# A change to a kernel

A Trainium2 kernel in raw Bass. Each change is traced through the code before it is run; then its result is given, and at the end why.

## The inputs

From the reference program:

~~~python
D_MODEL = 1024
BATCH = 1
SEQ = 512
DEPTH = 2
DEC_BATCH = 8
DEC_SEQ = 8
PAST_LEN = 2048
PAGE_SIZE = 128
N_META = 16
MLA_HEADS = 8
MLA_Q_RANK = 256
MLA_KV_RANK = 128
MLA_NOPE = 64
MLA_ROPE = 32
MLA_V = 64
MLA_SCALE = (MLA_NOPE + MLA_ROPE) ** -0.5
ROPE_THETA = 10000.0
Q_BLOCK = 128
GLA_HEADS = 4
GLA_DK = 32
GLA_DV = 64
GLA_GATE_RANK = 16
GLA_TAU = 16.0
ML_HEADS = 4
ML_DH = 64
ML_WIDTH = ML_HEADS * ML_DH
CONV_W = 4
CHUNK = 64
MIX_WIDTH = MLA_HEADS * MLA_V + GLA_HEADS * GLA_DV + ML_WIDTH
N_EXPERTS = 16
N_GROUPS = 4
E_PER_GROUP = N_EXPERTS // N_GROUPS
TOP_K = 2
D_EXPERT = 256
ALPHA = (2 * DEPTH) ** 0.25
BETA = (8 * DEPTH) ** -0.25
LN_EPS = 1e-5
RMS_EPS = 1e-6
IN_SIZES = (MLA_Q_RANK, MLA_KV_RANK, MLA_ROPE,
            GLA_HEADS * GLA_DK, GLA_HEADS * GLA_DK, GLA_HEADS * GLA_DV, GLA_GATE_RANK, GLA_HEADS * GLA_DV,
            ML_WIDTH, ML_WIDTH, ML_HEADS, ML_HEADS, ML_WIDTH)
D_IN = sum(IN_SIZES)
~~~

The reference program's inputs, by name, type and shape:

~~~text
x_prompt: float32 [1, 512, 1024]
x_sample: float32 [8, 8, 1024]
cache_kv_latent: float32 [2, 160, 128, 128]
cache_k_rope: float32 [2, 160, 128, 32]
state_gla: float32 [2, 8, 4, 32, 64]
state_mlstm_C: float32 [2, 8, 4, 64, 64]
state_mlstm_n: float32 [2, 8, 4, 64]
state_mlstm_m: float32 [2, 8, 4]
state_mlstm_conv: float32 [2, 8, 3, 256]
page_table: int32 [8, 16]
meta_tokens: float32 [16, 1024]
ln_in_g: float32 [1024]
ln_in_b: float32 [1024]
w_in: float32 [2, 1024, 1976]
mla_q_norm: float32 [2, 256]
mla_w_uq: float32 [2, 256, 768]
mla_kv_norm: float32 [2, 128]
mla_w_ukv: float32 [2, 128, 1024]
gla_w_a: float32 [2, 16, 128]
gla_b_a: float32 [2, 128]
gla_norm: float32 [2, 64]
ml_conv_w: float32 [2, 4, 256]
ml_conv_b: float32 [2, 256]
ml_w_q: float32 [2, 4, 64, 64]
ml_w_k: float32 [2, 4, 64, 64]
ml_b_i: float32 [2, 4]
ml_b_f: float32 [2, 4]
ml_norm: float32 [2, 256]
ml_skip: float32 [2, 256]
w_out: float32 [2, 1024, 1024]
ln1_g: float32 [2, 1024]
ln1_b: float32 [2, 1024]
ln2_g: float32 [2, 1024]
ln2_b: float32 [2, 1024]
router_w: float32 [1024, 16]
router_bias: float32 [16]
moe_w_gate: float32 [2, 16, 1024, 256]
moe_w_up: float32 [2, 16, 1024, 256]
moe_w_down: float32 [2, 16, 256, 1024]
~~~

## The kernel

This version passes the check below. Parts that the changes do not touch are left out, as marked.

~~~python
from contextlib import ExitStack
import numpy as np
import concourse.bass as bass
from concourse import mybir
F32 = mybir.dt.float32
I32 = mybir.dt.int32
BF16 = mybir.dt.bfloat16
ALU = mybir.AluOpType
ACT = mybir.ActivationFunctionType
AX = mybir.AxisListType
P = 128
D = 1024
KD = D // P
DEPTH = 2
# ... lines 15 to 17 left out
T = TP + NSEQ * TS
HALF = T // 2
TT = -(-T // P)
LAST = T - (TT - 1) * P
# ... lines 22 to 37 left out
E = 16
F = 256
ALPHA = float((2 * DEPTH) ** 0.25)
# ... lines 41 to 48 left out
SH = [slice(0, HALF), slice(HALF, T)]
COL = dict(cq=0, ckv=256, kr=384, gq=416, gk=544, gv=672, ga=928, gr=944, mu=1200, mv=1456, mi=1712, mo=1720)
CHUNKS = [("mu", 0), ("mu", 1), ("gq", 0), ("gk", 0), ("gv", 0), ("gv", 1), ("mv", 0), ("mv", 1),
          ("gr", 0), ("gr", 1), ("mo", 0), ("mo", 1), ("cq", 0), ("cq", 1), ("ckv", 0)]
# ... lines 53 to 58 stand in the diff
VROW, _n = {}, 0
for _k, _w in VEC:
    VROW[_k] = _n
    _n += DEPTH * _w
# ... lines 63 to 66 left out
def shape_constants():
# ... lines 68 to 73 left out
        full = np.zeros((P, a.shape[1]), f)
# ... lines 75 to 79 left out
    put("ones", np.ones((P, P)))
# ... lines 81 to 119 left out
def build(nc, I, O, at, ncols):
    with ExitStack() as ctx:
        def sb(name, shape, dt=F32):
            return ctx.enter_context(nc.sbuf_tensor(name, shape, dt))[tuple(slice(None) for _ in shape)]
        sems = {}
        def S(name):
            if name not in sems:
                sems[name] = ctx.enter_context(nc.semaphore(name))
            return sems[name]
        const = sb("const", [P, ncols])
        def cst(name, rows=P):
            a, w = at[name]
            return const[0:rows, a:a + w]
        ident, ones, block = cst("ident"), cst("ones"), cst("block")
# ... lines 134 to 142 left out
        routerw = sb("routerw", [P, KD, E])
        rbias = sb("rbias", [P, E])
        xT = sb("xT", [P, KD, T])
        zT = sb("zT", [P, KD, T])
        mix = sb("mix", [P, KD, T])
        wslot = sb("wslot", [P, NSLOT, KD, P])
        lnr = sb("lnr", [P, T])
        OVN = 28900
        over = sb("over", [P, OVN])
        ps = ctx.enter_context(nc.psum_tensor("ps", [P, 8, 512], F32))
        def col(name, l, k=0):
            r = VROW[name] + (l * VW[name] if name in VW else 0) + k
            return vec[:, r:r + 1]
# ... lines 156 to 158 left out
            def get(self, *dims):
                w = int(np.prod(dims))
                v = over[:, self.n:self.n + w]
                self.n += w
                assert self.n <= OVN, self.n
                if len(dims) == 2:
                    v = v.rearrange("p (a b) -> p a b", b=dims[1])
                elif len(dims) == 3:
                    v = v.rearrange("p (a b c) -> p a b c", b=dims[1], c=dims[2])
                elif len(dims) == 4:
                    v = v.rearrange("p (a b c d) -> p a b c d", b=dims[1], c=dims[2], d=dims[3])
                return v
        zflat = zT.rearrange("p a b -> p (a b)")
        mflat = mix.rearrange("p a b -> p (a b)")
        def tok(t, rows=P, cols=slice(0, D)):
            v = zflat[0:rows, t * D:(t + 1) * D] if t < 4 else mflat[0:rows, 0:D]
            return v[:, cols]
        def rows_of(t):
            return P if t < TT - 1 else LAST
# ... lines 178 to 242 left out
        qra = over[:, pq0:pq0 + 2 * T].rearrange("p (a b) -> p a b", b=T)
# ... lines 244 to 250 left out
        qrb = over[:, att.n - 2 * T:att.n].rearrange("p (a b) -> p a b", b=T)
        kgs = [kg0, zT.rearrange("p a b -> p (a b)")[:, 0:2 * KEYS_ROW * LAT].rearrange("p (s k) -> p s k", s=2)]
# ... lines 253 to 261 left out
        kro = lnr
        kT = kTr.get(2, PAST)
        assert kTr.n <= pq0
        krT = vt.rearrange("p a b -> p (a b)")[:, 0:2 * 512].rearrange("p (s k) -> p s k", s=2)
# ... lines 266 to 273 stand in the diff
        yt = moe.get(2, D)
        lnrow = moe.get(2, D)
        lists = Area(0)
        lists.n = moe.n - 2 * D - 2 * D
# ... lines 278 to 282 left out
        assert lists.n <= moe.n - 2 * D
        hot = xgT.rearrange("p a k n -> p (a k n)")[:, 0:2 * TT * P].rearrange("p (x t n) -> p x t n", x=2, t=TT)
        yg = over[:, 0:2 * TT * D].rearrange("p (a b) -> p a b", b=D)
        assert 2 * TT * D <= 2 * KD * 2 * F + 2 * 2 * D
        sc, sel, r3, r4 = (moe.get(TT, E) for _ in range(4))
        r12 = moe.get(2, TT, E)
        gs, gf, gn = (moe.get(TT, 4) for _ in range(3))
        gmax = moe.get(TT)
        gate = moe.get(2, TT)
        slotf = moe.get(2, TT)
# ... lines 293 to 298 stand in the diff
        bnst = sb("bnst", [P, TT, 2, 6])
        bnag = sb("bnag", [P, TT, 2])
        rstd = sb("rstd", [P, TT])
        shift = sb("shift", [P, TT])
        x_rows = nc.dram_tensor("x_rows", [T, D], F32, kind="Internal").ap()
        y_rows = nc.dram_tensor("y_rows", [NTILE * P, D], F32, kind="Internal").ap()
        def projection(j):
            name, part = CHUNKS[j]
            return dict(cq=cq, gv=gv, gr=gr, mv=mv, mo=mo)[name][:, part, :] if name not in ("ckv", "gq", "gk") \
                else dict(ckv=ckv, gq=gq, gk=gk)[name]
        def late_halves(c):
            n = 2 * (len(CHUNKS) - EARLY)
# ... lines 311 to 317 left out
        rel_sem = {"A": S("released_by_scalar"), "D": S("released_by_vector")}
        filled = S("bank_filled")
        def full(eng, key):
            eng.wait_ge(filled, index[key] + 1)
        def bank(key):
            return ps[:, index[key] % 8, :]
        def rel(ins, key, who):
            assert plan[index[key]] == who, key
            ins.then_inc(rel_sem[who], 1)
# ... lines 327 to 329 left out
            eng.drain().then_inc(S("stage_ended"), 1)
            eng.wait_ge(S("stage_ended"), 5 * barriers[name])
        def fetches(l, e):
# ... lines 333 to 339 stand in the diff
            mm = nc.tensor.matmul
            waited = {}
            def wait(name, v):
                pe.wait_ge(S(name), v)
# ... lines 344 to 349 left out
            def group(key, consumer):
                g = len(plan)
                plan.append(consumer)
                index[key] = g
                if g >= 8:
                    released(g - 8)
                return ps[:, g % 8, :]
            def drained(key):
                released(index[key])
            def done(ins):
# ... lines 360 to 377 stand in the diff
            done(tr(b[:, 0:P], vecrows[:, :], P))
            def to_features(n):
                wait("rows_normed", n + 1)
                wait("odd_rows_normed", n + 1)
                for k in range(KD):
                    for x in range(2):
                        b = group(("xin", n, k, x), "DA"[k % 2])
                        for t in ((0, 1, 2, 3), (4,))[x]:
                            q = rows_of(t)
                            i = tr(b[:, (t % 4) * P:(t % 4) * P + q], tok(t, q, slice(k * P, (k + 1) * P)), q)
                        done(i)
            to_features(0)
            for l in range(DEPTH):
                barrier(pe, "pe")
                def project(j, h):
                    u = wseq(l, "in", j)
                    wait(f"wslot{u % NSLOT}", 16 * (u // NSLOT + 1))
                    b = group(("in", l, j, h), "DA"[h] if CHUNKS[j][0] != "mu" else "A")
                    for k in range(KD):
                        i = mm(b[:, 0:HALF], wslot[:, u % NSLOT, k, :], xT[:, k, SH[h]], start=(k == 0), stop=(k == KD - 1))
                    done(i)
                    wlast[u] = ("in", l, j, 1)
                wait("state_rows_loaded", 32 * (l + 1))
                b = group(("stin", l), "D")
                for c in range(2):
                    i = tr(b[:, c * 32:(c + 1) * 32], srow[0:32, c * P:(c + 1) * P], 32)
# ... lines 404 to 415 left out
                drained(("small", l, 1))
# ... lines 417 to 441 left out
                drained(("in", l, EARLY - 1, 0))
                drained(("in", l, EARLY - 1, 1))
# ... lines 444 to 446 left out
                for c in range(NCH + 1):
# ... lines 448 to 475 left out
                    drained(("gtok", l, c))
                    drained(("ga_s", l, c))
# ... lines 478 to 506 left out
                    drained(("vtok", l, c))
                    drained(("qk", l, c))
# ... lines 509 to 524 left out
                    drained(("ktok", l, c))
# ... lines 526 to 611 left out
                drained(("wukT", l, 1))
                drained(("q", l, 3, 0))
                drained(("q", l, 3, 1))
# ... lines 615 to 620 left out
                drained(("kn", l, 3, 0))
                drained(("kn", l, 3, 1))
# ... lines 623 to 676 left out
                def mixed(u):
                    j, i_ = UNITS[u]
                    sl = u % 2
                    drained(("pp", l, u))
# ... lines 681 to 688 left out
                    drained(("pt", l, u, 0))
                    drained(("pt", l, u, 1))
# ... lines 691 to 697 left out
                drained(("vt", l, 4))
# ... lines 699 to 707 left out
                def scores_of(p_):
                    for s in range(2):
                        drained(("kT", l, p_, s, 3))
                        drained(("kT", l, p_, s, 2))
                        drained(("krT", l, p_, s))
# ... lines 713 to 738 left out
                def latents_of(p_):
                    drained(("psT", l, p_, 4))
                    drained(("psT", l, p_, 3))
# ... lines 742 to 752 left out
                def latents_turned(p_):
                    wait("so_scaled", l * (NSEQ // 2) + p_ + 1)
                    b = group(("oT", l, p_), "A")
                    done(tr(b[:, 0:P], osb, P))
                drained(("qlat", l))
# ... lines 758 to 768 left out
                drained(("oT", l, NSEQ // 2 - 1))
                b = group(("omla", l), "D")
                oh = oS.rearrange("p (s h t) -> p s h t", s=NSEQ, h=H)
                for hd in range(H):
                    i = mm(b[64 * (hd % 2):64 * (hd % 2) + 64, (hd // 2) * NS:(hd // 2 + 1) * NS], wukv[:, 512 + hd * MV:512 + (hd + 1) * MV], oh[:, :, hd, :],
                           start=True, stop=True)
# ... lines 775 to 805 stand in the diff
                mm(b[:, 4 * E:TT * E], cst("before")[0:LAST, :], r4[0:LAST, 4, :], start=False, stop=False)
                mm(b[:, TT * E:(TT + 1) * E], ones, r4[:, 0, :], start=False, stop=False)
                mm(b[:, E:TT * E], ones, r4[:, 0:1, :].to_broadcast([P, 4, E]), start=False, stop=False)
                for t in range(1, 4):
                    mm(b[:, (t + 1) * E:(TT + 1) * E], ones, r4[:, t:t + 1, :].to_broadcast([P, TT - t, E]), start=False, stop=False)
                done(mm(b[:, TT * E:(TT + 1) * E], ones[0:LAST, :], r4[0:LAST, 4, :], start=False, stop=True))
                wait("rows_hot", l + 1)
                b = group(("tokens", l), "D")
                for t in range(TT):
                    r = rows_of(t)
# ... lines 816 to 818 left out
                def turn(e):
                    wait(f"x_fetched{e % 3}", 16 * fetches(l, e))
                    for x in range(2):
                        b = group(("xg", l, e, x), "A")
                        for k in range(4):
                            i = tr(b[:, k * P:(k + 1) * P], xg[:, e % 3, (4 * x + k) * P:(4 * x + k + 1) * P], P)
                        done(i)
                def up(e):
                    wait(f"wgu{e % 2}", 32 * ((l * E + e) // 2 + 1))
                    for x in range(2):
                        drained(("xg", l, e, x))
# ... lines 830 to 839 left out
                def down(e):
                    wait(f"wdn{e % 2}", 16 * ((l * E + e) // 2 + 1))
                    drained(("hT", l, e))
# ... lines 843 to 858 left out
                def overflow(k, count):
                    with pe.If(count > k):
# ... lines 861 to 870 left out
                        for f in range(2):
                            i = tr(ps[:, 3, f * P:(f + 1) * P], hh[:, 0, f * P:(f + 1) * P], P)
# ... lines 873 to 882 left out
                if l + 1 < DEPTH:
# ... lines 884 to 888 left out
        def _(act):
            f_ = nc.scalar.activation
            def sig(ins, name, k=1):
                ins.then_inc(S(name), k)
            def log_of(key, out, scale, eps):
                full(act, key)
                rel(f_(out, bank(key)[:, 0:HALF], ACT.Ln, bias=eps, scale=scale), key, "A")
            def copy(key, dst, src, scale=None):
                full(act, key)
                if scale is None:
# ... lines 899 to 916 stand in the diff
                act.wait_ge(S("rows_var"), n + 1)
                f_(rstd, bnag[:, :, 1], ACT.Ln, bias=cst("epsln"))
                act.drain()
                sig(f_(rstd, rstd, ACT.Exp, scale=-0.5), "rows_root")
# ... lines 921 to 923 left out
                for t in range(1, TT, 2):
                    q = rows_of(t)
                    f_(tok(t, q), tok(t, q), ACT.Identity, bias=shift[0:q, t:t + 1], scale=rstd[0:q, t:t + 1])
                act.drain().then_inc(S("odd_rows_normed"), 1)
            def to_features(n, g, b, l):
                for k in range(1, KD, 2):
                    for x in range(2):
                        key = ("xin", n, k, x)
                        full(act, key)
                        q = slice(0, 512) if x == 0 else slice(512, T)
                        rel(f_(xT[:, k, q], bank(key)[:, 0:q.stop - q.start], ACT.Identity, bias=col(b, l, k), scale=col(g, l, k)), key, "A")
            root_of_rows(0)
            to_features(0, "ln_in_g", "ln_in_b", 0)
            for l in range(DEPTH):
                barrier(act, "act")
                for part in range(2):
                    copy(("in", l, part, 0), mup[:, part, CONV - 1:CONV - 1 + HALF], bank(("in", l, part, 0))[:, 0:HALF])
                    b = bank(("in", l, part, 1))
                    full(act, ("in", l, part, 1))
# ... lines 943 to 994 left out
                for c in range(NCH + 1):
# ... lines 996 to 1014 left out
                    if c == 3:
                        f_(mix[:, 4:6, :], gr, ACT.Exp, scale=-1.0).then_inc(S("gr_exp"), 1)
                    if c == 5:
                        f_(mo, mo, ACT.Exp, scale=-1.0).then_inc(S("mo_exp"), 1)
                act.drain().then_inc(S("chunks_out"), 1)
                act.wait_ge(filled, index[("nd", l, NCH)] + 1)
                f_(qm[:, 0:2, :], og, ACT.Square).then_inc(S("gla_sq"), 1)
# ... lines 1022 to 1112 left out
                def exps_of(p_):
                    act.wait_ge(S("ps_max"), l * (NSEQ // 2) + p_ + 1)
                    for q in range(5):
# ... lines 1116 to 1118 left out
                        i = f_(psm[:, q * 512:q * 512 + w], bank(key)[:, 0:w], ACT.Exp, bias=nmx[:, 0:1],
                               accum_out=sums[:, q:q + 1])
                        rel(i, key, "A")
# ... lines 1122 to 1124 left out
                for p_ in range(NSEQ // 2):
                    if p_ + 1 < NSEQ // 2:
                        keys_turned(p_ + 1)
                    for q in (1, 3):
                        copy(("psT", l, p_, q), psT[:, q * 512:(q + 1) * 512], bank(("psT", l, p_, q)))
                    if p_ + 1 < NSEQ // 2:
# ... lines 1131 to 1150 stand in the diff
                def gate_exp(e):
                    full(act, ("up", l, e))
                    if l * E + e >= 2:
                        act.wait_ge(S("h_done"), l * E + e - 1)
                    sig(f_(eh[:, e % 2, :], bank(("up", l, e))[:, 0:F], ACT.Exp, scale=-1.0), "hg_exp")
# ... lines 1156 to 1175 left out
                def overflow(k, count):
                    with act.If(count > k):
# ... lines 1178 to 1181 left out
                        f_(eh[:, 0, :], ps[:, 2, 0:F], ACT.Exp, scale=-1.0).then_inc(S(f"over_exp_{l}"), 1)
# ... lines 1183 to 1191 left out
                root_of_rows(l + 1, l + 1 < DEPTH)
                if l + 1 < DEPTH:
# ... lines 1194 to 1196 left out
        def _(dve):
            v = nc.vector
            tt, ts_, stt = v.tensor_tensor, v.tensor_scalar, v.scalar_tensor_tensor
            def sig(name):
                dve.drain().then_inc(S(name), 1)
# ... lines 1202 to 1219 stand in the diff
                v.reciprocal(x, x)
                dve.drain()
            def row_sums(t):
                q = rows_of(t)
                for x in range(2):
                    v.bn_stats(bnst[0:q, t, x, :], tok(t, q, slice(512 * x, 512 * x + 512)))
            def variances():
                dve.drain()
                for t in range(TT):
                    q = rows_of(t)
                    v.bn_aggr(bnag[0:q, t, :], bnst[0:q, t, :, :])
                sig("rows_var")
            def norm_rows(n):
                variances()
                dve.wait_ge(S("rows_root"), n + 1)
                stt(shift, bnag[:, :, 0], -1.0, rstd, ALU.mult, ALU.mult)
                sig("rows_shift")
                for t in range(0, TT, 2):
                    q = rows_of(t)
                    ts_(tok(t, q), tok(t, q), bnag[0:q, t, 0:1], rstd[0:q, t:t + 1], ALU.subtract, ALU.mult)
# ... lines 1240 to 1258 left out
            for l in range(DEPTH):
# ... lines 1260 to 1568 left out
                for p_ in range(NSEQ // 2):
# ... lines 1570 to 1574 left out
                    v.reciprocal(rs[:, 0:1], sums[:, 5:6])
# ... lines 1576 to 1579 left out
                    full(dve, key)
                    rel(ts_(osb, bank(key)[:, 0:LAT], rs[:, 0:1], None, ALU.mult), key, "D")
                    sig("so_scaled")
                    if p_ + 1 < NSEQ // 2:
# ... lines 1584 to 1597 stand in the diff
                dve.drain()
                se = sel.rearrange("p t (g e) -> p t g e", e=4)
                tt(pairs[:, :, :, 0:2], se[:, :, :, 0:4:2], se[:, :, :, 1:4:2], ALU.add)
                tt(pairs[:, :, :, 2:4], se[:, :, :, 0:2], se[:, :, :, 2:4], ALU.add)
# ... lines 1602 to 1606 left out
                other = sg4.unsqueeze(2).to_broadcast([P, 4 * TT, 4, 4])
                own = sg4.unsqueeze(3).to_broadcast([P, 4 * TT, 4, 4])
# ... lines 1609 to 1613 left out
                tt(gf, gs, gmax.unsqueeze(2).to_broadcast([P, TT, 4]), ALU.is_equal)
                tt(ties.rearrange("p g a b -> p g (a b)"), ties.rearrange("p g a b -> p g (a b)"),
                   cst("earlier4").unsqueeze(1).to_broadcast([P, 4 * TT, 16]), ALU.mult)
                dve.drain()
                v.tensor_tensor_scan(gn.rearrange("p t g -> p (t g)"), cst("reset4"), gf.rearrange("p t g -> p (t g)"), 0.0, ALU.mult, ALU.add)
                tt(beats, beats, ties, ALU.max)
                dve.drain()
                stt(gf, gn, 1.0, gf, ALU.is_equal, ALU.mult)
# ... lines 1622 to 1662 left out
                tt(in_tile, reach[:, :, :, 0:NTILE], reach[:, :, :, 1:NTILE + 1], ALU.subtract)
                dve.drain()
                stt(row12, row12, -float(P), slotf, ALU.mult, ALU.add)
                dve.drain()
                for t in range(TT):
                    for x in range(2):
                        ts_(hot[:, x, t, :], cst("iota"), row12[:, x, t:t + 1], cst("token")[:, t:t + 1], ALU.is_equal, ALU.mult)
# ... lines 1670 to 1673 left out
                rel(v.tensor_copy(fetch, bank(key)[:, 0:NTILE]), key, "D")
                sig("tokens_listed")
                for x in range(2):
                    tt(prod[:, x], r12[:, x], sc, ALU.mult)
                tt(tcmp, ovi.unsqueeze(1).to_broadcast([P, NOVER, E]), cst("iota")[:, 0:NOVER].unsqueeze(2).to_broadcast([P, NOVER, E]), ALU.is_le)
# ... lines 1679 to 1682 left out
                tt(gmax, gate[:, 0, :], gate[:, 1, :], ALU.add)
                ts_(dyn[:, 0:NOVER], tef[:, 0:NOVER], float(E - 1), None, ALU.min)
                v.tensor_copy(dyn[:, NOVER:NOVER + 1], ovi[:, E - 1:E])
                sig("overflow_known")
# ... lines 1687 to 1693 stand in the diff
                def gated(e_h, hg, hu, out):
                    ts_(e_h, e_h, 1.0, None, ALU.add)
                    dve.drain()
                    v.reciprocal(e_h, e_h)
# ... lines 1698 to 1701 left out
                def hidden(e):
# ... lines 1703 to 1705 left out
                    rel(gated(eh[:, e % 2, :], b[:, 0:F], b[:, F:2 * F], hh[:, e % 2, :]), key, "D")
# ... lines 1707 to 1749 left out
        def _(pool):
# ... lines 1751 to 1754 left out
            for l in range(DEPTH):
# ... lines 1756 to 1794 left out
                g.tensor_copy(kh[64:96, :, :], kro[64:96, 0:TP].unsqueeze(1).to_broadcast([ROPE, H, TP]))
                pool.drain().then_inc(S("keys_spread"), 1)
                for p_ in range(NSEQ // 2):
# ... lines 1798 to 1805 left out
                    for s in range(2):
                        sq_ = 2 * p_ + s
                        off = bass.IndirectOffsetOnAxis(ap=idx[:, sq_:sq_ + 1], axis=0)
                        g.indirect_dma_start(kgs[p_ % 2][:, s, :], None,
                                             I["cache_kv_latent"].rearrange("l n (a b) r -> (l n a) (b r)", b=KEYS_ROW), off)\
                            .then_inc(S(f"pages{s}_{p_ % 2}"), 16)
                        g.indirect_dma_start(krgs[p_ % 2][:, s, :], None,
                                             I["cache_k_rope"].rearrange("l n (a b) r -> (l n a) (b r)", b=KEYS_ROW), off)\
                            .then_inc(S(f"pages{s}_{p_ % 2}"), 16)
                barrier(pool, "pool")
# ... lines 1816 to 1822 stand in the diff
                    g.indirect_dma_start(xg[:, e % 3, :], None, x_rows, rows_at(fetch[:, e:e + 1])).then_inc(S(f"x_fetched{e % 3}"), 16)
                def fetch_overflow(k):
                    g.indirect_dma_start(xg[:, 1, :], None, x_rows, rows_at(fetch[:, E + k:E + k + 1])).then_inc(S(f"over_fetched_{l}"), 16)
# ... lines 1826 to 1840 left out
                for t in range(TT):
                    q = rows_of(t)
# ... lines 1843 to 1845 left out
            barrier(pool, "pool")
        @block_.sync
        def _(sp):
# ... lines 1849 to 1855 stand in the diff
                if j < len(CHUNKS):
                    c0 = COL[CHUNKS[j][0]] + P * CHUNKS[j][1]
                    src = I["w_in"][l][:, c0:c0 + P]
                else:
                    m = j - len(CHUNKS)
                    src = I["w_out"][l][:, m * P:(m + 1) * P]
                ld(wslot[:, u % NSLOT, :, :], src.rearrange("(k p) c -> p k c", p=P), f"wslot{u % NSLOT}")
            x = I["x_prompt"][0]
            full4 = zflat[:, 0:4 * D].rearrange("p (t d) -> p t d", d=D)
            ld(tok(0)[0:N_META], I["meta_tokens"], "x_loaded")
            ld(tok(0)[N_META:P], x[0:P - N_META, :], "x_loaded")
            ld(full4[:, 1:4, :], x[P - N_META:4 * P - N_META, :].rearrange("(t p) d -> p t d", p=P), "x_loaded")
            ld(tok(4)[0:N_META], x[4 * P - N_META:SEQ, :], "x_loaded")
            ld(tok(4)[N_META:N_META + NS], I["x_sample"].rearrange("s t d -> (s t) d"), "x_loaded")
            ld(const[:, :], I["consts"], "const_loaded")
            sp.wait_ge(S("vec_zeroed"), 1)
            src = dict(q_norm="mla_q_norm", kv_norm="mla_kv_norm", b_a="gla_b_a", conv_w="ml_conv_w", conv_b="ml_conv_b",
                       ml_norm="ml_norm", ml_skip="ml_skip", ln1_g="ln1_g", ln1_b="ln1_b", ln2_g="ln2_g", ln2_b="ln2_b")
            for name, w in VEC:
                r = VROW[name]
                if name == "gla_norm":
                    for a in range(2):
                        ld(vecrows[r:r + DEPTH, 64 * a:64 * a + 64], I["gla_norm"], "vec_loaded")
                elif name == "conv_w":
                    ld(vecrows[r:r + DEPTH * w, :], I["ml_conv_w"].rearrange("l i (k p) -> (l i k) p", p=P), "vec_loaded")
                else:
                    ld(vecrows[r:r + DEPTH * w, :], I[src[name]].rearrange("l (k p) -> (l k) p", p=P), "vec_loaded")
            for name in ("ln_in_g", "ln_in_b"):
                r = VROW[name]
                ld(vecrows[r:r + KD, :], I[name].rearrange("(k p) -> k p", p=P), "vec_loaded")
            ld(bif[:, 0:DEPTH], I["ml_b_i"].rearrange("l h -> h l"), "vec_loaded")
            ld(bif[:, DEPTH:2 * DEPTH], I["ml_b_f"].rearrange("l h -> h l"), "vec_loaded")
            def load_state_rows(l):
                ld(srow[0:24, :], I["state_mlstm_conv"][l].rearrange("s k w -> (s k) w"), "state_rows_loaded")
                ld(srow[24:32, :], I["state_mlstm_n"][l].rearrange("s h d -> s (h d)"), "state_rows_loaded")
            load_state_rows(0)
            for u in range(NSLOT):
                load_slot(u)
            for r in range(ROWS_PAGE):
                ld(ptab[r:P:ROWS_PAGE, :], I["page_table"].rearrange("s g -> g s"), "pages_table_loaded")
# ... lines 1896 to 1902 stand in the diff
                w = I["w_in"][l].rearrange("(k p) c -> p k c", p=P)
                kr = COL["kr"]
                for d0, s0, n in ((0, kr, ROPE), (32, kr + 16, 16), (48, kr, 16), (64, COL["ga"], GR), (96, COL["mi"], 2 * MH)):
                    ld(wsm[:, :, d0:d0 + n], w[:, :, s0:s0 + n], "wsmall_loaded")
                ld(wa[64:64 + GR, :], I["gla_w_a"][l], "rec_loaded")
                ld(sgs, I["state_gla"][l].rearrange("s h k v -> (h k) s v"), "rec_loaded")
                for j in range(2):
                    ld(cns[:, j, :, 0:DH], I["state_mlstm_C"][l][:, 2 * j:2 * j + 2].rearrange("s h d v -> (h d) s v"), "rec_loaded")
                ld(msS[0:4, :], I["state_mlstm_m"][l].rearrange("s h -> h s"), "rec_loaded")
                sp.wait_ge(S("rec_zeroed"), l + 1)
                for qk, nm in enumerate(("ml_w_q", "ml_w_k")):
                    for hd in range(MH):
                        a = slice(64 * (hd % 2), 64 * (hd % 2) + 64)
                        ld(wqk[a, qk, hd // 2, a], I[nm][l, hd], "wqk_loaded")
                sp.wait_ge(S("small_ready"), l + 1)
                ld(ig, small[96:100, :], "rows_moved")
                ld(fg, small[100:104, :], "rows_moved")
                if l + 1 < DEPTH:
                    sp.wait_ge(filled, index[("stin", l)] + 1)
                    load_state_rows(l + 1)
                for j in range(NSLOT, len(CHUNKS) + NSLOT):
                    load_slot(l * per + j)
                sp.wait_ge(S("gla_state"), (NCH + 1) * (l + 1))
                sp.wait_ge(S("ml_state"), (NCH + 1) * (l + 1))
                uq = I["mla_w_uq"][l].rearrange("(k p) (h c) -> k p h c", p=P, h=H)
# ... lines 1928 to 1931 left out
                ukv = I["mla_w_ukv"][l].rearrange("r (h c) -> r h c", h=H)
                for x in range(2):
                    ld(wukv[:, 512 * x:512 * (x + 1)].rearrange("p (h c) -> p h c", h=H), ukv[:, :, 64 * x:64 * (x + 1)], "att_loaded")
                barrier(sp, "sp")
                sp.wait_ge(S("ctok_ready"), l + 1)
# ... lines 1937 to 1940 left out
                sp.wait_ge(S("cache_rows_out"), 96 * (l + 1))
                barrier(sp, "sp")
                def load_expert(e):
                    if e >= 2:
                        sp.wait_ge(filled, index[("up", l, e - 2)] + 1)
                    for x, nm in enumerate(("moe_w_gate", "moe_w_up")):
                        ld(wgu[:, e % 2, :, x * F:(x + 1) * F], I[nm][l, e].rearrange("(k p) f -> p k f", p=P), f"wgu{e % 2}")
# ... lines 1948 to 1966 stand in the diff
                        ld(wgu[:, 0, :, x * F:(x + 1) * F], I[nm][l][bass.ds(e, 1)].rearrange("a (k p) f -> p (a k) f", p=P), f"over_weights_{l}")
                    ld(wdn[:, 0, :, :], I["moe_w_down"][l][bass.ds(e, 1)].rearrange("a (k p) d -> p (a k) d", p=P), f"over_weights_{l}")
                sp.wait_ge(S("overflow_known"), l + 1)
                count = sp.value_load(dyn[0:1, NOVER:NOVER + 1], min_val=0, max_val=NOVER)
                with sp.If(count > 0):
                    sp.wait_ge(filled, index[("dn", l, E - 2, 1)] + 1)
                    load_overflow(0)
                barrier(sp, "sp")
                def overflow(k, count):
                    with sp.If(count > k):
                        if k:
                            sp.wait_ge(S(f"over_down_{l}"), k)
                            load_overflow(k)
                        if k + 1 < NOVER:
# ... lines 1981 to 1989 stand in the diff
            for t in range(1, 4):
                sp.wait_ge(S("y_ready"), t + 1)
                ld(y[t * P - N_META:(t + 1) * P - N_META, :], tok(t), "y_out")
            sp.wait_ge(S("y_ready"), TT)
            ld(y[4 * P - N_META:SEQ, :], tok(4)[0:N_META], "y_out")
            ld(O["y_sample"].rearrange("s t d -> (s t) d"), tok(4)[N_META:N_META + NS], "y_out")
            sp.wait_ge(S("y_out"), 16 * (TT + 1))
            barrier(sp, "sp")
_INS = ["x_prompt", "x_sample", "cache_kv_latent", "cache_k_rope", "state_gla", "state_mlstm_C", "state_mlstm_n",
        "state_mlstm_m", "state_mlstm_conv", "page_table", "meta_tokens", "ln_in_g", "ln_in_b", "w_in", "mla_q_norm",
        "mla_w_uq", "mla_kv_norm", "mla_w_ukv", "gla_w_a", "gla_b_a", "gla_norm", "ml_conv_w", "ml_conv_b", "ml_w_q", "ml_w_k",
        "ml_b_i", "ml_b_f", "ml_norm", "ml_skip", "w_out", "ln1_g", "ln1_b", "ln2_g", "ln2_b", "router_w", "router_bias",
        "moe_w_gate", "moe_w_up", "moe_w_down"]
def _states(b, rows):
    return [(DEPTH, b, rows, LAT), (DEPTH, b, rows, ROPE), (DEPTH, b, GH, GK, GV), (DEPTH, b, MH, DH, DH), (DEPTH, b, MH, DH),
            (DEPTH, b, MH), (DEPTH, b, CONV - 1, MH * DH)]
# ... lines 2006 to 2008 left out
def kernel(**inputs):
# ... lines 2010 to 2016 left out
    ins["consts"] = nc.dram_tensor("in_consts", table.shape, _mybir.dt.float32, kind="ExternalInput").ap()
    for name in _INS:
        a = _np.ascontiguousarray(inputs[name])
        arrays["in_" + name] = a
        ins[name] = nc.dram_tensor("in_" + name, a.shape, _mybir.dt.from_np(a.dtype), kind="ExternalInput").ap()
# ... lines 2022 to 2026 left out
~~~

## The check

Each version is built for the chip and then run in the instruction-level simulator with its race detector on. The run must end, and the outputs must be finite and agree with the reference within bounds. A version can fail by a data race, a semaphore race, a deadlock, NaN or inf, wrong values, a read of memory that it has not written, or a refusal by the build. The simulator fills memory that was never written with NaN and refuses most reads of bytes that still belong to an earlier tile.

## Change 1, to the kernel above

~~~diff
--- before.py
+++ after.py
@@ -53,6 +53,8 @@
 EARLY = 8
 NTAIL = (CONV - 1) * (1 + NSEQ)
 NSLOT = 4
+PARTS = [slice(0, 3 * P), slice(3 * P, T)]
+TILES = [(0, 1, 2), (3, 4)]
 SMALL = 104
 VEC = [("q_norm", 2), ("kv_norm", 1), ("b_a", 1), ("gla_norm", 1), ("conv_w", 8), ("conv_b", 2), ("ml_norm", 2),
        ("ml_skip", 2), ("ln1_g", 8), ("ln1_b", 8), ("ln2_g", 8), ("ln2_b", 8)]
@@ -266,8 +268,11 @@
         moe = Area(0)
         wgu = moe.get(2, KD, 2 * F)
         wdn = moe.get(2, 2, D)
+        moe_xg = moe.n
         xg = moe.get(3, D)
         xgT = moe.get(2, KD, P)
+        moe_eh = moe.n
+        assert moe_eh - moe_xg >= TT * D
         eh = moe.get(2, F)
         hh = moe.get(2, F)
         hT = moe.get(2, 2, P)
@@ -293,6 +298,11 @@
         ov, ovi, ob = (moe.get(E) for _ in range(3))
         tcmp = moe.get(NOVER, E)
         tef = moe.get(NOVER + 1)
+        wrest = moe.get(KD - NSLOT, KD, P)
+        at_eh = moe_eh
+        zs = [over[:, at_eh:at_eh + KD * 3 * P].rearrange("p (k n) -> p k n", k=KD),
+              lnrow.rearrange("p a n -> p (a n)")[:, 0:KD * (T - 3 * P)].rearrange("p (k n) -> p k n", k=KD)]
+        rn = over[:, moe_xg:moe_xg + TT * D].rearrange("p (t d) -> p t d", d=D)
         slot = sb("slot", [P, 2, TT], I32)
         fetch = sb("fetch", [P, NTILE], I32)
         dyn = sb("dyn", [P, NOVER + 1], I32)
@@ -333,7 +343,7 @@
             return l * len(range(e % 3, E, 3)) + e // 3 + 1
         wlast = {}
         def wseq(l, what, j):
-            return l * (len(CHUNKS) + KD) + (j if what == "in" else len(CHUNKS) + j)
+            return l * (len(CHUNKS) + NSLOT) + (j if what == "in" else len(CHUNKS) + j)
         block_ = ctx.enter_context(nc.Block())
         @block_.tensor
         def _(pe):
@@ -360,18 +370,6 @@
                 ins.then_inc(filled, 1)
             def tr(out, in_, n):
                 return nc.tensor.transpose(out, in_, ident[0:n, 0:n])
-            def layer_norm(n):
-                for h in range(2):
-                    b = group(("mean", n, h), "D")
-                    for k in range(KD):
-                        i = mm(b[:, 0:HALF], ones, zT[:, k, SH[h]], start=(k == 0), stop=(k == KD - 1))
-                    done(i)
-                for h in range(2):
-                    wait("ln_squared", 2 * n + h + 1)
-                    b = group(("var", n, h), "A")
-                    for k in range(KD):
-                        i = mm(b[:, 0:HALF], ones, xT[:, k, SH[h]], start=(k == 0), stop=(k == KD - 1))
-                    done(i)
             wait("const_loaded", 16)
             wait("vec_loaded", 16 * (len(VEC) + 5))
             b = group("vec", "A")
@@ -775,31 +773,73 @@
                 done(i)
                 drained(("omla", l))
                 barrier(pe, "pe")
-                for m in range(KD):
-                    u = wseq(l, "out", m)
-                    wait(f"wslot{u % NSLOT}", 16 * (u // NSLOT + 1))
-                    for h in range(2):
-                        b = group(("out", l, m, h), "D")
+                def out_projection(part, m):
+                    w = PARTS[part].stop - PARTS[part].start
+                    if m < NSLOT:
+                        u = wseq(l, "out", m)
+                        wait(f"wslot{u % NSLOT}", 16 * (u // NSLOT + 1))
+                        weights = wslot[:, u % NSLOT]
+                        wlast[u] = ("out", l, 1, m)
+                    else:
+                        wait("w_out_rest", 16 * ((KD - NSLOT) * l + m - NSLOT + 1))
+                        weights = wrest[:, m - NSLOT]
+                    b = group(("out", l, part, m), "D")
+                    for k in range(KD):
+                        i = mm(b[:, 0:w], weights[:, k, :], mix[:, k, PARTS[part]], start=(k == 0), stop=(k == KD - 1))
+                    done(i)
+                def sums_turned(t):
+                    part = 0 if t < 3 else 1
+                    o, q = (t - 3 * part) * P, rows_of(t)
+                    drained(("out", l, part, KD - 1))
+                    for x in range(2):
+                        b = group(("zr", l, t, x), "DA"[x])
+                        for k in range(4):
+                            i = tr(b[0:q, k * P:(k + 1) * P], zs[part][:, 4 * x + k, o:o + q], P)
+                        done(i)
+                def features_turned(part):
+                    wait("low_normed", TT * l + TILES[part][-1] + 1)
+                    wait("high_normed", TT * l + TILES[part][-1] + 1)
+                    for k in range(KD):
+                        b = group(("xf", l, part, k), "DA"[k % 2])
+                        for a, t in enumerate(TILES[part]):
+                            q = rows_of(t)
+                            i = tr(b[:, a * P:a * P + q], rn[0:q, t, k * P:(k + 1) * P], q)
+                        done(i)
+                def routed(part):
+                    drained(("xf", l, part, KD - 2))
+                    drained(("xf", l, part, KD - 1))
+                    b = group(("route", l, part), "A")
+                    for a, t in enumerate(TILES[part]):
+                        r = rows_of(t)
                         for k in range(KD):
-                            i = mm(b[:, 0:HALF], wslot[:, u % NSLOT, k, :], mix[:, k, SH[h]], start=(k == 0), stop=(k == KD - 1))
-                        done(i)
-                    wlast[u] = ("out", l, m, 1)
-                drained(("out", l, KD - 1, 1))
-                layer_norm(l)
-                wait("ln_done", l + 1)
-                b = group(("route", l), "A")
-                for t in range(TT):
-                    r = P if t < TT - 1 else LAST
-                    for k in range(KD):
-                        i = mm(b[0:r, t * E:(t + 1) * E], xT[:, k, t * P:t * P + r], routerw[:, k, :], start=(k == 0), stop=(k == KD - 1))
-                done(i)
-                for t in range(TT):
+                            i = mm(b[0:r, a * E:(a + 1) * E], xT[:, k, t * P:t * P + r], routerw[:, k, :], start=(k == 0), stop=(k == KD - 1))
+                    done(i)
+                def rows_turned(t):
                     q = rows_of(t)
                     for x in range(2):
                         b = group(("xt", l, t, x), "A")
                         for k in range(4):
                             i = tr(b[0:q, k * P:(k + 1) * P], xT[:, 4 * x + k, t * P:t * P + q], P)
                         done(i)
+                for m in range(KD):
+                    out_projection(0, m)
+                for t in range(3):
+                    out_projection(1, t)
+                    sums_turned(t)
+                for m in range(3, 6):
+                    out_projection(1, m)
+                features_turned(0)
+                out_projection(1, 6)
+                for t in range(3):
+                    rows_turned(t)
+                out_projection(1, 7)
+                sums_turned(3)
+                sums_turned(4)
+                routed(0)
+                features_turned(1)
+                routed(1)
+                rows_turned(3)
+                rows_turned(4)
                 wait("onehots", l + 1)
                 b = group(("rank", l), "D")
                 mm(b[:, 0:4 * E], cst("before"), r4[:, 0:4, :], start=True, stop=False)
@@ -899,18 +939,6 @@
                     rel(f_(dst, src, ACT.Copy), key, "A")
                 else:
                     rel(f_(dst, src, ACT.Copy, scale=scale), key, "A")
-            def layer_norm(n):
-                for h in range(2):
-                    act.wait_ge(S("ln_centred"), 2 * n + h + 1)
-                    sig(f_(xT[:, :, SH[h]], zT[:, :, SH[h]], ACT.Square), "ln_squared")
-                for h in range(2):
-                    log_of(("var", n, h), lnr[:, SH[h]], 1.0 / D, cst("epsln"))
-                act.drain()
-                sig(f_(lnr, lnr, ACT.Exp, scale=-0.5), "ln_root")
-                for k in range(KD):
-                    act.wait_ge(S("ln_scaled"), KD * n + k + 1)
-                    f_(xT[:, k, :], xT[:, k, :], ACT.Identity, bias=col("ln1_b", n, k))
-                act.drain().then_inc(S("ln_done"), 1)
             copy("vec", vec[:, :], bank("vec")[:, 0:P])
             act.drain().then_inc(S("vec_ready"), 1)
             def root_of_rows(n, rows=True):
@@ -1131,20 +1159,53 @@
                         exps_of(p_ + 1)
                     copy(("oT", l, p_), oS[:, p_ * P:(p_ + 1) * P], bank(("oT", l, p_))[:, 0:P])
                 barrier(act, "act")
-                layer_norm(l)
-                act.wait_ge(S("logits_zeroed"), l + 1)
-                key = ("route", l)
-                full(act, key)
-                b = bank(key).rearrange("p (t e) -> p t e", e=E)
-                f_(sc[:, 0:4, :], b[:, 0:4, :], ACT.Exp, scale=-1.0)
-                rel(f_(sc[0:LAST, 4, :], b[0:LAST, 4, :], ACT.Exp, scale=-1.0), key, "A")
-                act.drain().then_inc(S("logits_exp"), 1)
-                for t in range(TT):
+                f_(rstd[:, 0:1], cst("one"), ACT.Sqrt)
+                def root(t):
+                    q = rows_of(t)
+                    act.wait_ge(S("row_variance"), TT * l + t + 1)
+                    f_(rstd[0:q, t:t + 1], bnag[0:q, t, 1:2], ACT.Sqrt, bias=cst("epsln", q))
+                    act.drain().then_inc(S("row_deviation"), 1)
+                def high_normed(t):
+                    q = rows_of(t)
+                    act.wait_ge(S("row_shift"), TT * l + t + 1)
+                    key = ("zr", l, t, 1)
+                    full(act, key)
+                    rel(f_(rn[0:q, t, 512:D], bank(key)[0:q, :], ACT.Identity, bias=shift[0:q, t:t + 1], scale=rstd[0:q, t:t + 1]), key, "A")
+                    act.drain().then_inc(S("high_normed"), 1)
+                def features(part):
+                    n = PARTS[part].stop - PARTS[part].start
+                    for k in range(1, KD, 2):
+                        key = ("xf", l, part, k)
+                        full(act, key)
+                        rel(f_(xT[:, k, PARTS[part]], bank(key)[:, 0:n], ACT.Identity, bias=col("ln1_b", l, k), scale=col("ln1_g", l, k)), key, "A")
+                def rows_turned(t):
                     q = rows_of(t)
                     for x in range(2):
                         copy(("xt", l, t, x), tok(t, q, slice(512 * x, 512 * x + 512)), bank(("xt", l, t, x))[0:q, :])
-                    if t >= 3:
-                        act.drain().then_inc(S("x_rows_turned"), 1)
+                for t in range(3):
+                    root(t)
+                    high_normed(t)
+                features(0)
+                for t in range(3):
+                    rows_turned(t)
+                act.drain().then_inc(S("x_rows_turned"), 1)
+                root(3)
+                root(4)
+                high_normed(3)
+                high_normed(4)
+                act.wait_ge(S("logits_zeroed"), l + 1)
+                key = ("route", l, 0)
+                full(act, key)
+                rel(f_(sc[:, 0:3, :], bank(key)[:, 0:3 * E].rearrange("p (t e) -> p t e", e=E), ACT.Exp, scale=-1.0), key, "A")
+                features(1)
+                key = ("route", l, 1)
+                full(act, key)
+                f_(sc[:, 3, :], bank(key)[:, 0:E], ACT.Exp, scale=-1.0)
+                rel(f_(sc[0:LAST, 4, :], bank(key)[0:LAST, E:2 * E], ACT.Exp, scale=-1.0), key, "A")
+                act.drain().then_inc(S("logits_exp"), 1)
+                for t in (3, 4):
+                    rows_turned(t)
+                    act.drain().then_inc(S("x_rows_turned"), 1)
                 def x_in(e):
                     for x in range(2):
                         copy(("xg", l, e, x), xgT[:, e % 2, 4 * x:4 * x + 4, :], bank(("xg", l, e, x)).rearrange("p (k n) -> p k n", k=4))
@@ -1202,18 +1263,6 @@
             def copy(key, dst, src):
                 full(dve, key)
                 rel(v.tensor_copy(dst, src), key, "D")
-            def layer_norm(n, g, l):
-                for h in range(2):
-                    key = ("mean", n, h)
-                    full(dve, key)
-                    z = zT[:, :, SH[h]]
-                    i = stt(z, bank(key)[:, 0:HALF].unsqueeze(1).to_broadcast([P, KD, HALF]), -1.0 / D, z, ALU.mult, ALU.add)
-                    rel(i, key, "D")
-                    sig("ln_centred")
-                dve.wait_ge(S("ln_root"), n + 1)
-                for k in range(KD):
-                    stt(xT[:, k, :], zT[:, k, :], col(g, l, k), lnr, ALU.mult, ALU.mult)
-                    sig("ln_scaled")
             def one_over_one_plus(x):
                 ts_(x, x, 1.0, None, ALU.add)
                 dve.drain()
@@ -1584,14 +1633,53 @@
                         maxima_of(p_ + 1)
                 copy(("omla", l), mix[:, 0:4, TP:T], bank(("omla", l))[:, 0:4 * NS].rearrange("p (j t) -> p j t", j=4))
                 barrier(dve, "dve")
-                for m in range(KD):
-                    for h in range(2):
-                        key = ("out", l, m, h)
-                        full(dve, key)
-                        rel(stt(zT[:, m, SH[h]], xT[:, m, SH[h]], ALPHA, bank(key)[:, 0:HALF], ALU.mult, ALU.add), key, "D")
-                layer_norm(l, "ln1_g", l)
                 v.memset(sc, 1.0)
                 sig("logits_zeroed")
+                def summed(part, m):
+                    key = ("out", l, part, m)
+                    full(dve, key)
+                    n = PARTS[part].stop - PARTS[part].start
+                    rel(stt(zs[part][:, m, :], xT[:, m, PARTS[part]], ALPHA, bank(key)[:, 0:n], ALU.mult, ALU.add), key, "D")
+                def moments(t):
+                    q = rows_of(t)
+                    for x in range(2):
+                        full(dve, ("zr", l, t, x))
+                        v.bn_stats(bnst[0:q, t, x, :], bank(("zr", l, t, x))[0:q, :])
+                    dve.drain()
+                    v.bn_aggr(bnag[0:q, t, :], bnst[0:q, t, :, :])
+                    sig("row_variance")
+                def low_normed(t):
+                    q = rows_of(t)
+                    dve.wait_ge(S("row_deviation"), TT * l + t + 1)
+                    v.reciprocal(rstd[0:q, t:t + 1], rstd[0:q, t:t + 1])
+                    dve.drain()
+                    stt(shift[0:q, t:t + 1], bnag[0:q, t, 0:1], -1.0, rstd[0:q, t:t + 1], ALU.mult, ALU.mult)
+                    sig("row_shift")
+                    key = ("zr", l, t, 0)
+                    rel(ts_(rn[0:q, t, 0:512], bank(key)[0:q, :], bnag[0:q, t, 0:1], rstd[0:q, t:t + 1], ALU.subtract, ALU.mult), key, "D")
+                    sig("low_normed")
+                def features(part):
+                    n = PARTS[part].stop - PARTS[part].start
+                    for k in range(0, KD, 2):
+                        key = ("xf", l, part, k)
+                        full(dve, key)
+                        rel(ts_(xT[:, k, PARTS[part]], bank(key)[:, 0:n], col("ln1_g", l, k), col("ln1_b", l, k), ALU.mult, ALU.add), key, "D")
+                for m in range(KD):
+                    summed(0, m)
+                for t in range(3):
+                    summed(1, t)
+                    moments(t)
+                    low_normed(t)
+                for m in range(3, 6):
+                    summed(1, m)
+                features(0)
+                summed(1, 6)
+                summed(1, 7)
+                moments(3)
+                moments(4)
+                low_normed(3)
+                low_normed(4)
+                features(1)
                 dve.wait_ge(S("logits_exp"), l + 1)
                 one_over_one_plus(sc)
                 tt(sel, sc, rbias[:, :].unsqueeze(1).to_broadcast([P, TT, E]), ALU.add)
@@ -1687,7 +1775,7 @@
                 v.reciprocal(gmax, gmax)
                 dve.drain()
                 tt(gate, gate, gmax.unsqueeze(1).to_broadcast([P, 2, TT]), ALU.mult)
-                dve.wait_ge(S("x_rows_written"), 32 * (l + 1))
+                dve.wait_ge(S("x_rows_written"), 48 * (l + 1))
                 for t in range(TT):
                     q = rows_of(t)
                     ts_(tok(t, q), tok(t, q), ALPHA, None, ALU.mult)
@@ -1816,7 +1904,7 @@
                 def rows_at(ids):
                     return bass.IndirectOffsetOnAxis(ap=ids, axis=0)
                 pool.wait_ge(S("tokens_listed"), l + 1)
-                pool.wait_ge(S("x_rows_written"), 32 * (l + 1))
+                pool.wait_ge(S("x_rows_written"), 48 * (l + 1))
                 for e in range(E):
                     if e >= 3:
                         pool.wait_ge(filled, index[("xg", l, e - 3, 1)] + 1)
@@ -1849,7 +1937,7 @@
             def ld(dst, src, name):
                 return sp.dma_start(dst, src, allow_slow_non_contiguous=True).then_inc(S(name), 16)
             def load_slot(u):
-                per = len(CHUNKS) + KD
+                per = len(CHUNKS) + NSLOT
                 l, j = u // per, u % per
                 if u >= NSLOT:
                     sp.wait_ge(filled, index[wlast[u - NSLOT]] + 1)
@@ -1896,7 +1984,7 @@
             ld(y_rows[E * P:NTILE * P, :].rearrange("(i p) d -> p i d", p=P), over[:, 0:D].unsqueeze(1).to_broadcast([P, NOVER, D]), "rows_cleared")
             ld(routerw[:, :, :], I["router_w"].rearrange("(k p) e -> p k e", p=P), "router_loaded")
             ld(rbias[:, :], I["router_bias"].rearrange("(a e) -> a e", a=1).to_broadcast([P, E]), "router_loaded")
-            per = len(CHUNKS) + KD
+            per = len(CHUNKS) + NSLOT
             sp.wait_ge(S("rows_cleared"), 16)
             for l in range(DEPTH):
                 barrier(sp, "sp")
@@ -1948,19 +2036,24 @@
                     if e >= 2:
                         sp.wait_ge(filled, index[("dn", l, e - 2, 1)] + 1)
                     ld(wdn[:, e % 2, :, :], I["moe_w_down"][l, e].rearrange("(k p) d -> p k d", p=P), f"wdn{e % 2}")
+                for m in range(NSLOT, KD):
+                    ld(wrest[:, m - NSLOT], I["w_out"][l][:, m * P:(m + 1) * P].rearrange("(k p) c -> p k c", p=P), "w_out_rest")
                 load_expert(0)
                 load_expert(1)
-                for j in range(NSLOT, KD):
-                    load_slot(l * per + len(CHUNKS) + j)
+                sp.wait_ge(S("x_rows_turned"), 3 * l + 1)
+                ld(x_rows[0:3 * P, :].rearrange("(t p) d -> p t d", p=P), full4[:, 0:3, :], "x_rows_written")
+                sp.wait_ge(S("x_rows_turned"), 3 * l + 2)
+                ld(x_rows[3 * P:4 * P, :], tok(3), "x_rows_written")
+                sp.wait_ge(S("x_rows_turned"), 3 * l + 3)
+                ld(x_rows[4 * P:T, :], tok(4, LAST), "x_rows_written")
                 if l == DEPTH - 1:
                     for a, nm in enumerate(("ln2_g", "ln2_b")):
                         ld(lnrow[:, a, :], I[nm][l:l + 1, :].to_broadcast([P, D]), "ln_rows_loaded")
-                sp.wait_ge(S("x_rows_turned"), 2 * l + 1)
-                ld(x_rows[0:4 * P, :].rearrange("(t p) d -> p t d", p=P), full4, "x_rows_written")
-                sp.wait_ge(S("x_rows_turned"), 2 * l + 2)
-                ld(x_rows[4 * P:T, :], tok(4, LAST), "x_rows_written")
                 for e in range(2, E):
                     load_expert(e)
+                if l + 1 < DEPTH:
+                    for j in range(NSLOT):
+                        load_slot((l + 1) * per + j)
                 def load_overflow(k):
                     e = sp.value_load(dyn[0:1, k:k + 1], min_val=0, max_val=E - 1)
                     for x, nm in enumerate(("moe_w_gate", "moe_w_up")):
@@ -1981,9 +2074,6 @@
                             overflow(k + 1, count)
                 overflow(0, count)
                 barrier(sp, "sp")
-                if l + 1 < DEPTH:
-                    for j in range(NSLOT):
-                        load_slot((l + 1) * per + j)
             y = O["y_prompt"][0]
             sp.wait_ge(S("y_ready"), 1)
             ld(y[0:P - N_META, :], tok(0)[N_META:P], "y_out")
~~~

### Trace

1. The diff, in order.
   - PARTS and TILES split T into columns 0:384 and 384:T.
   - `moe_xg` and `moe_eh` mark offsets. `wrest`, `zs` and `rn` are new views in `over`.
   - `wseq`/`per` now count 15+4 slot loads per layer. `layer_norm` goes from PE, ACT and DVE.
   - PE gets `out_projection`, `sums_turned`, `features_turned`, `routed` and `rows_turned`, with groups "out", "zr", "xf", "route" and "xt".
   - ACT gets `root`, `high_normed`, `features` and `rows_turned`. DVE gets `summed`, `moments`, `low_normed` and `features`.
   - `x_rows_written` goes from 32 to 48 per layer and `x_rows_turned` from 2 to 3.
   - SP loads `wrest` on `w_out_rest`, writes `x_rows` in three pieces, and prefetches the next layer's slots earlier.

2. Space in `over`, in words. wgu 8192 and wdn 4096 make `moe_xg`=12288. xg 3072 and xgT 2048 make `moe_eh`=17408. The difference is 5120 = TT*D, so the new assertion holds exactly. eh, hh and hT end at 18944, yt at 20992, lnrow at 23040. The small tables reach about 23654+17*NOVER, and `wrest` adds 4096. The sum stays below 28900 for any NOVER up to about 67. Nothing is refused here.

3. Do the views overlap live data? T is 528+64=592, so part 1 is 208 wide. zs[0] covers 17408:20480 (eh, hh, hT, part of yt), and zs[1] uses 1664 of lnrow's 2048 words. rn covers xg and xgT. The early `load_expert(0)` and `(1)` fill only wgu and wdn. The lnrow load waits for `x_rows_turned` 3*l+3, which ACT gives after all of zs[1] has been turned. The x_fetched gathers into xg wait for `tokens_listed`. The views are closed.

4. Bank release order, engine D. PE plans out(0,0..7), out(1,0), zr(0,0), out(1,1), zr(1,0), out(1,2), zr(2,0), out(1,3..5), xf(0,even), out(1,6), out(1,7), zr(3,0), zr(4,0), xf(1,even). DVE releases in that same order. Engine A: zr(0..2,1), xf(0,odd), xt(0..2), zr(3,1), zr(4,1), route 0, xf(1,odd), route 1, xt(3), xt(4). ACT matches. Do both engines read bank zr(t,1) at once? DVE's `bn_stats` reads it before `row_variance`, and ACT reads it after `row_shift`, which follows. No PSUM collision arises.

5. Does the row normalisation wait properly? `row_variance` TT*l+t+1 is signalled after bn_aggr, ACT's Sqrt gives `row_deviation`, DVE's reciprocal and shift give `row_shift`, and both halves give `low_normed` and `high_normed`. On tile 2 of layer 0 each reaches 3, and `features_turned(0)` waits for 0+2+1=3. On layer 1's last tile it is 5+4+1=10. `cst("one")` is defined, if anywhere, in omitted lines, so it carries no finding.

6. `wslot` sequence: 19 uses per layer; layer 1 begins at u=19. The prefetch `load_slot((l + 1) * per + j)` waits for `wlast[u - NSLOT]`, which for the out slots is now ("out", l, 1, m), the last reader. `x_rows_written` gets 3 DMAs of 16, so 48 per layer is the full total. These counts agree.

7. `w_out_rest`. SP issues four loads with no wait between them: `ld(wrest[:, m - NSLOT], ..., "w_out_rest")`, each adding 16. PE waits `16 * ((KD - NSLOT) * l + m - NSLOT + 1)`. In layer 0, m=4 waits for 16, m=5 for 32, m=6 for 48, m=7 for 64. Is reaching 16 proof that load m=4 has landed? The Trainium skill's page on DMA says completion is not FIFO per issuing engine. It also says two DMAs in flight on one semaphore can fill each other's count, since each transfer runs on up to 16 engines that finish independently. So partial completions of loads m=5..7 can make up the 16 while part of `wrest[:,0]` is missing. The other slot weights avoid this with one semaphore per slot (`wslot{u % NSLOT}`), and `wgu` waits for the pair's total of 32. Only m=7 waits for the full total. In layer 1 the waits are 80, 96, 112 and 128, with the same four in flight. The wait at m=4 can be met by different increments: a semaphore race.

8. `rows_turned(0)` on PE reads `xT[:, 4 * x + k, t * P:t * P + q]`, which DVE (even k) and ACT (odd k) write in `features(0)`. What orders it? The `drained(("xf", l, part, KD - 2))` pair sits in `routed(0)`, which comes later. Between `features_turned(0)` and xt(0,0) only the bank reuse waits remain. With xf(0,0..7) taking eight groups, out(1,6) waits for xf(0,0), xt(0,0) for xf(0,1), and xt(0,1) for xf(0,2). Yet xt(0,0) reads k=0..3 and xt(0,1) reads k=4..7. The writes of k=2,3 and of 4..7 are therefore not awaited. That is a data race on xT, on later instructions than step 7's. By xt(2,1) the wait has reached only xf(0,6).

9. Other reads of xT: `summed(1,6)` reads part 1 columns while `features(0)` writes part 0, so they are disjoint. `routed(1)` drains both last xf keys first. `rows_turned(3)` and `(4)` follow it and are covered.

10. Two faults stand. The partial wait on `w_out_rest` is met first, at out(0,4) of layer 0, before any row of z is turned, and it is a wait that increments of four concurrent loads can satisfy. The unsynchronised xT read at xt(0,0) comes later in the same layer and would be a data race. A failure is expected, with the semaphore race the likelier first report, unless same-queue loads are taken as ordered, in which case the data race is next.

Verdict before the run: it fails with a semaphore race (chance of passing: 6 in 100).

### Result

The version failed with a semaphore race.

~~~text
SemaphoreRace: PE (I-2253) waits for semaphore $147 w_out_rest >= 16, which can be met by SP (I-12705) (incremented it to 16) and also by SP (I-12708) (incremented it to 64): on hardware the wait may pass after either.
~~~

## Trying a fix

Step 7 found it: PE's wait for 16 on w_out_rest is the one at m=4, and SP's I-12705 and I-12708 fit the first and fourth loads. Each load gets its own semaphore. Step 8's unawaited xT writes also need drains before `rows_turned(0)`.

~~~diff
--- before.py
+++ after.py
@@ -782,5 +782,5 @@
                         wlast[u] = ("out", l, 1, m)
                     else:
-                        wait("w_out_rest", 16 * ((KD - NSLOT) * l + m - NSLOT + 1))
+                        wait(f"w_out_rest{m - NSLOT}", 16 * (l + 1))
                         weights = wrest[:, m - NSLOT]
                     b = group(("out", l, part, m), "D")
@@ -831,4 +831,6 @@
                 features_turned(0)
                 out_projection(1, 6)
+                drained(("xf", l, 0, KD - 2))
+                drained(("xf", l, 0, KD - 1))
                 for t in range(3):
                     rows_turned(t)
@@ -2038,5 +2040,5 @@
                     ld(wdn[:, e % 2, :, :], I["moe_w_down"][l, e].rearrange("(k p) d -> p k d", p=P), f"wdn{e % 2}")
                 for m in range(NSLOT, KD):
-                    ld(wrest[:, m - NSLOT], I["w_out"][l][:, m * P:(m + 1) * P].rearrange("(k p) c -> p k c", p=P), "w_out_rest")
+                    ld(wrest[:, m - NSLOT], I["w_out"][l][:, m * P:(m + 1) * P].rearrange("(k p) c -> p k c", p=P), f"w_out_rest{m - NSLOT}")
                 load_expert(0)
                 load_expert(1)
~~~

Each semaphore receives one load per layer, so 16 and 32 are full totals and a barrier separates the layers. Three more semaphores should fit. The two drains wait for the last even and odd xT writes; DVE and ACT reach those releases without needing any later PE group, so no deadlock follows. A fault hidden in the overlapping views, or one resting on left-out lines, remains the main risk. Chance of passing: 71 in 100.

The patched version failed with a data race.

~~~text
RaceCondition: Single-core race (core 0)
WRITE(rstd) without proper synchronization with prior op WRITE(rstd) which is Activation instruction #287, but this WRITE is only synchronized with Activation instructions through #286.
Prior Instruction I-7319 : ACT Activation wait:S[stage_ended]>=15 out=[dt.float32@rstd_set:[[5, 128], [1, 1]]] in=[dt.float32@const_set+2319:[[4098, 128], [1, 1]], 0, 1, 0] func=ActivationFunctionType.Sqrt 
Current Instruction I-7321 : ACT Activation wait:S[row_variance]>=1 out=[dt.float32@rstd_set:[[5, 128], [1, 1]]] in=[dt.float32@bnag_set+1:[[10, 128], [1, 1]], dt.float32@const_set+2317:[[4098, 128], [1, 1]], 1, 0] func=ActivationFunctionType.Sqrt 
~~~

### A second try, on top of the first

The semaphore race no longer shows; another fault, older than the first patch, does. I-7319 is the new `f_(rstd[:, 0:1], cst("one"), ACT.Sqrt)`, which waits for `stage_ended` >= 15. I-7321 is the Sqrt of `root(0)`, which waits for `row_variance` >= 1 and writes the same column `rstd[0:q, 0:1]`. `row_variance` comes from DVE and does not depend on the earlier Sqrt, so I-7321 is synchronized with Activation instructions only through #286, while the earlier write is #287. Change 1 added both writes with no drain between. The repair chosen here is to finish the first write before the second. One `act.drain()` directly after the first Sqrt does so once per layer and keeps both instructions; the other `root(t)` calls write separate columns.

~~~diff
--- before.py
+++ after.py
@@ -1163,4 +1163,5 @@
                 barrier(act, "act")
                 f_(rstd[:, 0:1], cst("one"), ACT.Sqrt)
+                act.drain()
                 def root(t):
                     q = rows_of(t)
~~~

The drain completes the first write of column 0 before `root(0)` overwrites it, the form already used between the Ln and Exp on `rstd`. It adds no semaphore, count, space or cross-engine wait, so it cannot deadlock. The three weight semaphores and the xT drains stay. The remaining risk is a further fault later in the layer that this report hid, such as in the reused views or left-out lines. Chance of passing: 77 in 100.

The patched version passed the check.

The pass confirms that both reported faults are gone: the count on `w_out_rest` and the two writes to column 0 of `rstd`; the patched version was not run on a chip. The patch cures them, the second at the price of one ACT drain per layer. The second try speaks of three weight semaphores; there are four, `w_out_rest0` to `w_out_rest3`, which is three more than before the first patch. The xT drains were never tested alone, so no run shows step 8's race. They also hold xt(0,0), which reads k = 0..3, until the copies of k = 4..7 are done, an overlap given up.

## Why change 1 failed

The first rule comes from the Trainium skill's page on DMA: a transfer's up to 16 engines finish independently, so a count shared by several loads in flight shows which load has landed only at the full total. In the kernel before the change these columns went through `wslot`, with one semaphore per slot, `f"wslot{u % NSLOT}"`, and a wait on `wlast` before each reload.

A chip could be harmed: PE could multiply by a `wrest` slice that had only partly landed. The same page records stale partitions on trn2 from this pattern; this kernel was not run on a chip.

The second run showed a second fault, between two ACT writes. Its rule is the check's: of two ACT writes to the same bytes, the later has to be synchronized with the earlier one, though both are on the same engine, and a wait on another engine's semaphore does not supply that when the signal does not depend on the first write. The drain meets that rule; no run on a chip shows whether these two writes do harm without it. Before the change, `barrier(act, "act")` was followed by `layer_norm(l)`, which did not write `rstd`.

The trace in hindsight. The forecast was right. Step 7 decided it: its layer 0 waits of 16, 32, 48, 64 and layer 1 waits of 80, 96, 112, 128 recount correctly, and the message names the first of them.

The trace missed the second fault that the runs showed. Step 5 looked at the Sqrt that reads `cst("one")` only for whether that name is defined, not for its output `rstd[:, 0:1]`, which `root(0)` writes again. Step 10 therefore counted two faults and left this one out.

Step 8's fault recounts too: with eight banks, xt(0,0) has waited only as far as xf(0,1) and xt(0,1) as far as xf(0,2), while they read k = 0..3 and 4..7. No run settles it, since neither message names xT and the drains against it were already in the first patch. The patched version waits for xf(0,6) and xf(0,7) before `rows_turned(0)`.

To carry over. When weights move from one semaphore per slot to several loads in flight on one shared semaphore, check whether any wait asks for less than the total of all the loads in flight; on trn2 such a count does not show which load has landed. Check also where a warm-up instruction on ACT writes: if a later ACT instruction writes those bytes again, the race detector asks for a drain or another ordering between the two.
